# A change to a kernel

A Trainium2 kernel in Tile. Each change is traced through the code before it is run; then its result is given, and at the end why.

## The inputs

From the reference program:

~~~python
D_MODEL = 1024
BATCH = 1
SEQ = 512
DEPTH = 1
PLE_DIM = 256
EPS = 1e-6
SSD_HEADDIM = 64
SSD_INNER = D_MODEL
SSD_HEADS = SSD_INNER // SSD_HEADDIM
SSD_GROUPS = 2
SSD_STATE = 128
SSD_CONV = 4
SSD_CHUNK = 128
SSD_CONV_CH = SSD_INNER + 2 * SSD_GROUPS * SSD_STATE
CONF_CH = D_MODEL
CONF_KERNEL = 31
OFF_XBC = SSD_INNER
OFF_DT = OFF_XBC + SSD_CONV_CH
OFF_GLU = OFF_DT + SSD_HEADS
OFF_GATE = OFF_GLU + 2 * CONF_CH
N_IN = OFF_GATE + 2 * D_MODEL
N_GROUPS = 4
EXPERTS_PER_GROUP = 8
N_EXPERTS = N_GROUPS * EXPERTS_PER_GROUP
TOP_K = 2
D_EXPERT = 512
MOE_BLOCK = 256
kernel_name = 'hybrid_ssd_conformer_hmoe_block'
~~~

The reference program's inputs, by name, type and shape:

~~~text
x: float32 [1, 512, 1024]
p: float32 [1, 1, 512, 256]
norm_mix_g: float32 [1, 1024]
w_in: float32 [1, 1024, 6672]
ssd_conv_w: float32 [1, 4, 1536]
ssd_conv_b: float32 [1, 1536]
ssd_dt_bias: float32 [1, 16]
ssd_a_log: float32 [1, 16]
ssd_d: float32 [1, 16]
ssd_norm_g: float32 [1, 1024]
w_ssd_out: float32 [1, 1024, 1024]
conf_dw_w: float32 [1, 31, 1024]
conf_dw_b: float32 [1, 1024]
conf_ln_g: float32 [1, 1024]
conf_ln_b: float32 [1, 1024]
w_conf_out: float32 [1, 1024, 1024]
w_o: float32 [1, 1024, 1024]
norm_ffn_g: float32 [1, 1024]
router_group_w: float32 [1, 1024, 4]
router_group_b: float32 [1, 4]
router_expert_w: float32 [1, 1024, 32]
router_expert_b: float32 [1, 32]
expert_w_gate: float32 [1, 32, 1024, 512]
expert_w_up: float32 [1, 32, 1024, 512]
expert_w_down: float32 [1, 32, 512, 1024]
norm_ple_g: float32 [1, 1024]
w_ple_gate: float32 [1, 1024, 1024]
w_ple_proj: float32 [1, 256, 1024]
final_norm_g: float32 [1024]
~~~

## The kernel

This version passes the check below. Parts that the changes do not touch are left out, as marked.

~~~python
from collections import defaultdict
import math
from contextlib import ExitStack
import concourse.bass as bass
import concourse.tile as tile
from concourse import mybir
from concourse._compat import with_exitstack
F32 = mybir.dt.float32
F32R = mybir.dt.float32r
BF = mybir.dt.bfloat16
I32 = mybir.dt.int32
AF = mybir.ActivationFunctionType
# ... lines 13 to 45 left out
GROUPS = []
CAP = []
for _g in PLAN:
    GROUPS.append([])
    for _t in _g.split():
# ... lines 51 to 55 left out
        GROUPS[-1].append(_q)
# ... lines 57 to 69 left out
    0.0, 1.5, 0.5, 1.0, 2.5], lna=[1.0, 2.0, 1.0, 1.5, 2.0, 2.5, 1.5, 2.5], ln2=2.5, lnr=3.0, ln3=[3.5, 3.5,
    4.5, 5.0, 5.5, 5.5, 5.5, 6.0])
_o = 0
for _n, _w in (("slot", 2 * SL), ("desc", PER), ("sel", NEXP), ("rank", 2 * NEXP), ("addv", NEXP),
               ("eid", 1), ("cap", NEXP), ("cap0", NEXP), ("i2", SL)):
    _CST[_n] = (_o, _w)
    _o += _w
NCST = _o
class Parts:
    def __init__(self, tiles, n):
        self.tiles = tiles
        self.n = n
    def __getitem__(self, i):
        t = self.tiles[i[1] // self.n]
        return t[i[0], i[2]] if self.n == 1 else t[i[0], i[1] % self.n, i[2]]
class Timed:
    def __init__(self, eng, clock, cost):
        self.eng = eng
        self.clock = clock
        self.cost = cost
    def __getattr__(self, name):
        f = getattr(self.eng, name)
        def call(*a, **k):
            o = k["out"] if "out" in k else a[0] if a else None
            if o is not None and hasattr(o, "shape"):
                n = 1
                for v in o.shape[1:]:
                    n *= v
                self.clock[0] += self.cost(n, name)
            return f(*a, **k)
        return call
class Core:
    def __init__(self, nc):
        self.nc = nc
        self.pe = [0.0]
        self.dve = [0.0]
        self.vector = Timed(nc.vector, self.dve, lambda n, f: n / 960 + (0.13 if f == "scalar_tensor_tensor" else 0.07))
        self.tensor = Timed(nc.tensor, self.pe, lambda n, f: max(0.107, n / 2350))
    def __getattr__(self, name):
        return getattr(self.nc, name)
@with_exitstack
def tile_hybrid(ctx: ExitStack, tc: tile.TileContext, x, p, chan, rowv, rows, cst, w_in, w_ssd, w_conf, w_o,
                rw, eg, eu, ed, w_pg, w_pp, out, dbg=None):
    nc = Core(tc.nc)
    sb = ctx.enter_context(tc.tile_pool(name="sb", bufs=1))
    ps = ctx.enter_context(tc.tile_pool(name="ps", bufs=1, space=bass.MemoryType.PSUM))
    dr = ctx.enter_context(tc.tile_pool(name="dr", bufs=1, space=bass.MemoryType.DRAM))
    ctx.enter_context(tc.manual_schedule())
    def st(shape, dt, tag, bufs=1):
        return sb.tile(shape, dt, name=tag, tag=tag, bufs=bufs)
    def acc():
        return ps.tile([128, 512], F32, name="acc", tag="acc", bufs=6)
    def acc2():
        return ps.tile([128, 512], F32, name="acc2", tag="acc2", bufs=2)
    def mm(o, a, b, start, stop):
        nc.tensor.matmul(o, a, b, start=start, stop=stop)
        if b.dtype == F32:
            nc.pe[0] += max(0.1, 3 * o.shape[-1] / 2370)
    chv = st([128, NCHAN], F32, "chan")
    nc.gpsimd.dma_start(chv, chan)
    def ch(n, i, w=1):
        o = _CH[n][0]
        return chv[:, o + i:o + i + w]
    rwv = st([128, rowv.shape[1]], F32, "rowv")
    nc.gpsimd.dma_start(rwv, rowv.to_broadcast([128, rowv.shape[1]]))
    ident = st([128, 128], F32, "ident")
    nc.gpsimd.memset(ident, 0.0)
    nc.gpsimd.affine_select(out=ident, in_=ident, compare_op=OP.not_equal, fill=1.0, base=0,
                            pattern=[[-1, 128]], channel_multiplier=1)
    tri = st([128, 128], F32, "tri")
    nc.gpsimd.memset(tri, 1.0)
    nc.gpsimd.affine_select(out=tri, in_=tri, compare_op=OP.is_ge, fill=0.0, base=0,
                            pattern=[[1, 128]], channel_multiplier=-1)
    ones = st([128, 128], F32, "ones")
    nc.gpsimd.memset(ones, 1.0)
    identr = st([128, 128], F32R, "identr")
    nc.vector.tensor_copy(identr, ident)
    negm = st([128, 128], F32, "k2", 4)
    nc.gpsimd.memset(negm, 0.0)
    nc.gpsimd.affine_select(out=negm, in_=negm, compare_op=OP.is_ge, fill=-1e30, base=0,
# ... lines 150 to 155 stand in the diff
        x = st([128, w], F32, "rsx", 2)
        nc.vector.tensor_scalar(x, ss, 1.0 / n, EPS, op0=OP.mult, op1=OP.add)
        return x
    def rstd_of(x, w):
        i = st([128, w], I32, "rsi")
        nc.vector.tensor_scalar(i, x.bitcast(I32), 1, None, op0=OP.logical_shift_right)
        nc.vector.tensor_scalar(i, i, -1.0, 1597463007.0, op0=OP.mult, op1=OP.add)
        nc.vector.tensor_scalar(x, x, -0.5, None, op0=OP.mult)
        r = st([128, w], F32, "rst", 3)
        y = i.bitcast(F32)
        t = st([128, w], F32, "rsx", 2)
        for _ in range(3):
            if w == 1:
                nc.vector.scalar_tensor_tensor(t, y, x, y, op0=OP.mult, op1=OP.mult)
            else:
                nc.vector.tensor_mul(t, y, y)
                nc.vector.tensor_mul(t, t, x)
            nc.vector.scalar_tensor_tensor(r, t, 1.5, y, op0=OP.add, op1=OP.mult)
            y = r
        return r
    def split_t(dsth, dstl, src, g):
        if g is not None:
            nc.scalar.activation(dsth, src, AF.Copy, scale=g)
            nc.vector.scalar_tensor_tensor(dstl, src, g, dsth, op0=OP.mult, op1=OP.subtract)
        else:
            nc.scalar.copy(dsth, src)
            nc.vector.tensor_sub(dstl, src, dsth)
    pend = {}
    def page(shape, dt, key):
        v = pend.pop(key, None)
        if v is None:
            v = st([128, 4 * T], dt, "w", PAGES)
            pend[key] = v[:, 2 * T:]
            v = v[:, :2 * T]
        return v.rearrange("p (a b) -> p a b", b=shape[2]) if len(shape) == 3 else v
    def pages(n, dt):
        k = object()
        return Parts([page([128, 2, T], dt, k) for _ in range(n)], 2)
    al = slice(None)
    LAG = TUNE["lag"]
    LEAD = TUNE["lead"]
    units = []
    loads = []
    jobs = defaultdict(list)
    state = {"pairs": 0, "n": 0, "load": 0, "room": 4, "split": 0, "lo": 0, "credit": 0, "top": 0}
    def load(src, wide):
        loads.append(dict(src=src, wide=wide))
        return loads[-1]
    def unit(src, mms, cost=0.0, plain=False):
        srcs = [] if src is None else src if isinstance(src, list) else [src]
        units.append(dict(lds=[load(s, plain) for s in srcs], mms=mms, cost=cost, plain=plain))
        return len(units) - 1
    def job(n, f, *a):
        jobs[n].append((f, a))
    tasks = []
    def task(early, late, cost, f, *a):
        tasks.append((early, late, cost, f, a))
    def pump():
        while state["load"] < len(loads):
            ld = loads[state["load"]]
            if state["room"] <= (1 if ld["wide"] else 0):
                return
            src = ld["src"]()
            if ld["wide"]:
                state["room"] -= 2
                ld["t"] = st([128] + list(src.shape[1:]), F32, "w", PAGES)
            else:
                state["room"] -= 1
                ld["t"] = page([128] + list(src.shape[1:]), F32, "raw")
            nc.sync.dma_start(ld["t"], src)
            state["load"] += 1
    def free(n):
        state["room"] += n
    def split_hi():
        n = state["split"]
        if n >= len(units):
            return False
        u = units[n]
        if u["lds"] and not u["plain"]:
            ld = u["lds"][0]
# ... lines 236 to 241 left out
            u["wh"], u["wl"] = [page(list(u["raw"].shape), F32R, n) for _ in range(2)]
# ... lines 243 to 245 left out
    def split_lo():
# ... lines 247 to 250 left out
        u = units[n]
# ... lines 252 to 264 left out
    def fill_pe(n, room):
        while room > 0:
            t = min((t for t in tasks if t[0] <= n), key=lambda t: t[1], default=None)
            if t is None:
# ... lines 269 to 273 left out
    def after(u):
# ... lines 275 to 279 left out
        while True:
            t = min((t for t in tasks if t[0] <= n), key=lambda t: t[1], default=None)
            if t is None or (state["credit"] <= 0 and t[1] > n):
# ... lines 283 to 286 left out
    def step():
# ... lines 288 to 296 left out
        u = units[n]
# ... lines 298 to 301 left out
        elif u["mms"] is not None:
            u["mms"](u["wh"], u["wl"])
        after(u)
    def run(upto=None):
        while state["n"] < (len(units) if upto is None else upto):
            step()
# ... lines 308 to 321 left out
    def tokproj(key, w, ah, alo, n, done=None, pre=None):
        first = None
        for kb in range(4):
            def mms(wh, wl, kb=kb):
                if kb == 0:
                    P[key, n] = [acc() for _ in range(NT)]
                for c in range(NT):
# ... lines 329 to 335 left out
                    if kb == 3 and done is not None:
                        done(c)
            if kb == 3 and pre is not None:
                pre()
            i = unit(block(w, kb * 256, 256, n * 512, 512), mms)
            first = i if first is None else first
        return first
    xl, xn = [Parts([page([128, D], F32, "x") for _ in range(NT)], 1) for _ in range(2)]
# ... lines 344 to 366 left out
    cj = [None] * KD
# ... lines 368 to 391 left out
    live = [0]
# ... lines 393 to 434 left out
    def xbc(j):
# ... lines 436 to 453 left out
        def trans():
            if not xs:
                xs.extend(pages(2, F32) for _ in range(2))
# ... lines 457 to 476 left out
        pt = [None, None]
# ... lines 478 to 510 left out
        pt = acc()
# ... lines 512 to 520 left out
    def dt1():
# ... lines 522 to 525 left out
        nc.vector.tensor_add(raw, p2[:, :64].rearrange("p (c n) -> p c n", n=16), rwv[:, None, 0:16].to_broadcast(W))
# ... lines 527 to 532 left out
    def dt2():
# ... lines 534 to 551 left out
        nc.vector.scalar_tensor_tensor(dta, dt, -1.0, S["ea"][:, None, :].to_broadcast(W), op0=OP.mult, op1=OP.mult)
# ... lines 553 to 595 left out
    C = [dict() for _ in range(NT)]
# ... lines 597 to 604 left out
    def ssd_decay(c, q):
        cs = slice(c * 128, (c + 1) * 128)
        pg = acc()
        mm(pg, identr, negr[:, None, :].to_broadcast([128, 4, 128]), True, False)
        for i in range(4):
            hh = 4 * q + i
            mm(pg[:, i * 128:(i + 1) * 128], S["sl"][:, hh:hh + 1].to_broadcast([48, 128]), S["hm"][:, cs],
# ... lines 612 to 617 left out
    def ssd_mix(c, q):
        m = C[c]["m", q]
        g = q // 2
        nc.vector.tensor_tensor(m, m, C[c]["cb"][:, g:g + 1, :].to_broadcast([128, 4, 128]), op=OP.mult)
# ... lines 622 to 628 left out
    def ssd_skip(c):
        y = st([128, D], F32, "k4", 2)
        for g in range(2):
            gs = slice(g * 512, (g + 1) * 512)
            nc.vector.tensor_tensor(r3(y[:, gs]), r3(xs[g][al, c, al]),
                                    rwv[:, 32 + 8 * g:40 + 8 * g, None].to_broadcast(B8), op=OP.mult)
# ... lines 635 to 656 left out
    def ssd_carry(c, g):
# ... lines 658 to 662 left out
        else:
            nw = prev[g]
            nc.vector.tensor_tensor(r3(nw), r3(nw), S["cd"][:, c, g * 8:(g + 1) * 8, None].to_broadcast(B8), op=OP.mult)
# ... lines 666 to 681 left out
        pt = acc()
# ... lines 683 to 744 left out
    at = {}
    n = 0
    for w in seq:
        at[w] = n
# ... lines 749 to 784 left out
    def ln2():
# ... lines 786 to 788 left out
        nc.vector.tensor_tensor(t, ident[:, None, :].to_broadcast(w), r[:, :, None].to_broadcast(w), op=OP.mult)
# ... lines 790 to 823 left out
        pt = []
# ... lines 825 to 861 left out
    def p_tr(k):
        pt = acc()
        for c in range(NT):
            nc.tensor.transpose(pt[:, c * 128:(c + 1) * 128], pj["p"][:, c, k * 128:(k + 1) * 128], ident)
        if k == 0:
            pj["h"], pj["l"] = [page([128, 2, T], F32R, "ph") for _ in range(2)]
# ... lines 868 to 879 left out
    NO = len(units)
# ... lines 881 to 883 left out
    NB = len(units)
# ... lines 885 to 890 left out
    def rout_load():
        gf = st([128, D], F32, "bt")
        nc.gpsimd.dma_start(gf, rows[0:1, :].to_broadcast([128, D]))
# ... lines 894 to 896 left out
    def rout_scale():
        rws = R["rws"]
        nc.vector.tensor_tensor(rws, rws, ch("ffng", 0, KD)[:, :, None].to_broadcast([128, KD, 36]), op=OP.mult)
# ... lines 900 to 907 left out
        pt = acc()
# ... lines 909 to 952 left out
    def small(shape):
        n = 1
        for v in shape[1:]:
            n *= v
        b = next(b for b in banks if b[1] + n <= 512)
        v = b[0][:shape[0], b[1]:b[1] + n]
        b[1] += n
        if len(shape) == 3:
            v = v.rearrange("p (a b) -> p a b", b=shape[2])
        elif len(shape) == 4:
            v = v.rearrange("p (a b c) -> p a b c", b=shape[2], c=shape[3])
# ... lines 964 to 988 left out
    GW = {gi: QS * len(g) for gi, g in enumerate(GROUPS)}
# ... lines 990 to 994 left out
    def gu_unit(gi, q, i, kp):
        quad = GROUPS[gi][q]
        def mms(ws):
            if kp == 0:
                PG[gi, q, i] = acc()
            for kk in range(4):
                k = 4 * kp + kk
                strips(PG[gi, q, i], XT[gi, k // 2][:, k % 2, q * QS:(q + 1) * QS], [w[:, kk, :] for w in ws], quad,
                       k == 0, k == KD - 1)
        return unit([lambda b=m[0]: weights((eg, eu)[i], b)[:, 4 * kp:4 * kp + 4, :] for m in quad], mms, BT["mm"],
                    True)
    def d_unit(gi, q, fp):
        quad = GROUPS[gi][q]
# ... lines 1008 to 1025 left out
        pt = acc()
# ... lines 1027 to 1030 left out
        HT[gi, q] = t
    def one_hot(gi):
        if gi == 0:
            G["ohs"] = st([128, 2, NT, 2 * QS], F32R, "w", PAGES)
        return G["ohs"][:, gi % 2]
    def hot(gi, q):
        if q == 0:
            G["oh", gi] = one_hot(gi)
        for b, j0, ns in GROUPS[gi][q]:
            r = ns * ST
            o = q * QS + j0 * ST
            nc.vector.tensor_tensor(G["oh", gi][:, :, o:o + r], cs_("slot")[:, None, :r].to_broadcast([128, NT, r]),
                                    R["pos"][:, :, b:b + 1].to_broadcast([128, NT, r]), op=OP.is_equal)
    def hot_first(c):
        if c == 0:
            G["oh", 0] = one_hot(0)
        w = [128, 4, 2 * ST]
        nc.vector.tensor_tensor(G["oh", 0][:, c].rearrange("p (j s) -> p j s", s=2 * ST),
                                cs_("slot")[:, None, :2 * ST].to_broadcast(w),
                                R["pos"][:, c, :4, None].to_broadcast(w), op=OP.is_equal)
    def disp_mm(gi, kp, pt, a):
        w = GW[gi]
        for kk in range(2):
            k = 2 * kp + kk
            for c in range(NT):
                mm(pt[:, kk * w:(kk + 1) * w], R[("u2h", "u2l")[a]][:, c, k * 128:(k + 1) * 128],
                   G["oh", gi][:, c, :w], a == 0 and kk == 0 and c == 0, a == 1 and kk == 1 and c == NT - 1)
    def disp_out(gi, kp, pt):
        w = GW[gi]
        t = st([128, 2, w], F32, "cj", 9)
        nc.scalar.copy(t, pt[:, :2 * w].rearrange("p (k s) -> p k s", k=2))
        XT[gi, kp] = t
    def disp(gi, kp):
        pt = acc()
        for a in range(2):
            disp_mm(gi, kp, pt, a)
        disp_out(gi, kp, pt)
    def back(gi, q):
        oh = G["oh", gi]
        po = acc()
        for c in range(NT):
            mm(po[:, c * 128:(c + 1) * 128], oh[:, c, q * QS:(q + 1) * QS], identr, True, True)
        t = st([128, T], F32R, "glu", 3)
        nc.scalar.copy(t, po)
        G["oht", gi, q] = t
        pg = acc()
        for c in range(NT):
            for a in range(2):
                mm(pg[:, :NEXP], oh[:, c, q * QS:(q + 1) * QS], R["gat"][:, c, a], c == 0 and a == 0,
                   c == NT - 1 and a == 1)
        gt = st([128, 1], F32, "gt", 4)
        for b, j0, ns in GROUPS[gi][q]:
            for j in range(j0, j0 + ns):
                js = slice(j * ST, (j + 1) * ST)
                nc.vector.tensor_copy(gt[js], pg[js, b:b + 1])
        G["gt", gi, q] = gt
    def y_hi(gi, q, n):
        if n == 0:
            G["y", gi, q] = [st([128, D], F32R, t, b) for t, b in ((("ct", 1), ("btok", 1)), (("k4", 2), ("bt", 1)))[q]]
        ns = slice(n * 512, (n + 1) * 512)
        nc.scalar.activation(G["y", gi, q][0][:, ns], PY[gi, q][n], AF.Copy, scale=G["gt", gi, q])
    def y_lo(gi, q, n):
        a, b = G["y", gi, q]
        ns = slice(n * 512, (n + 1) * 512)
        nc.vector.scalar_tensor_tensor(b[:, ns], PY[gi, q][n], G["gt", gi, q], a[:, ns], op0=OP.mult, op1=OP.subtract)
    def combine(gi, c, n):
        po = acc()
        nq = len(GROUPS[gi])
        for q in range(nq):
            for a in range(2):
                mm(po, G["oht", gi, q][:, c * 128:(c + 1) * 128], G["y", gi, q][a][:, n * 512:(n + 1) * 512],
                   q == 0 and a == 0, q == nq - 1 and a == 1)
        hv = hh_["h"][:, c, n * 512:(n + 1) * 512]
        nc.vector.tensor_add(hv, hv, po)
    def p_unit(n):
        def mms(wh, wl):
            for c in range(NT):
                p_mm(c, wh, wl)
                p_out(n, c)
        return unit(lambda: w_pp.rearrange("(k p) n -> p k n", p=128)[:, :, n * 512:(n + 1) * 512], mms, 5.5)
# ... lines 1111 to 1122 stand in the diff
            for k in range(2):
                job(first - 3 + k, p_tr, k)
            job(first - 2, free, 2)
            job(first - 2, free, -8)
        for q in range(len(g)):
            for kp in range(2):
                for i in range(2):
                    u = gu_unit(gi, q, i, kp)
            job(u - 1, hid_act, gi, q)
            job(u, hid_mul, gi, q)
            job(u, fill_now, BT["fill"][0])
            job(u, hid_tr, gi, q)
            job(u, fill_now, BT["fill"][1])
            if last:
                job(u - 1, free, -2)
            for f in range(2):
                u = d_unit(gi, q, f)
            task(combined, u - 1, 1.4, back, gi, q)
            if last:
                job(u - 1, free, -2)
            for n in range(2):
                job(u, y_hi, gi, q, n)
                job(u, y_lo, gi, q, n)
        if last:
            for n in range(2):
                for c in range(NT):
                    job(u, combine, gi, c, n)
# ... lines 1150 to 1156 stand in the diff
            job(o, hot, gi + 1, q)
        for kp in range(4):
            task(o + 1, u, 0.115 * 16, disp, gi + 1, kp)
    for i in range(3):
        unit(None, None)
    NC = len(units)
    E = {}
    def e_sq(c, n):
        hv = hh_["h"][:, c, n * 512:(n + 1) * 512]
        j = st([128, 512], BF, "k2", 4)
        nc.scalar.activation(j, hv, AF.Square, accum_out=E["ss"][:, c, n:n + 1])
    def e_rstd(cs):
        t = st([128, len(cs)], F32, "dt")
        nc.vector.scalar_tensor_tensor(t, E["ss"][:, cs[0]:cs[-1] + 1, 1], 1.0 / D, E["x"][:, cs[0]:cs[-1] + 1],
                                       op0=OP.mult, op1=OP.add)
        return rstd_of(t, len(cs))
    def e_ms():
        E["x"] = st([128, NT], F32, "dtA")
        nc.vector.tensor_scalar(E["x"], E["ss"][:, :, 0], 1.0 / D, EPS, op0=OP.mult, op1=OP.add)
    def e_all():
        e_ms()
        E["r"] = st([128, NT], F32, "et")
        nc.vector.tensor_scalar(E["r"], e_rstd(range(NT)), 0.5, None, op0=OP.mult)
    def e_tr(k):
        if k == 0:
            E["h"] = st([128, KD, T], F32R, "uh")
            E["l"] = st([128, KD, T], F32R, "ul")
        pt = acc()
        for c in range(NT):
            nc.tensor.transpose(pt[:, c * 128:(c + 1) * 128], hh_["h"][:, c, k * 128:(k + 1) * 128], ident)
        split_t(E["h"][:, k, :], E["l"][:, k, :], pt, ch("pleg", k))
    def e_mm(o, c, k, wh, wl):
        cs = slice(c * 128, (c + 1) * 128)
        mm(o, E["h"][:, k, cs], wh, k == 0, False)
        mm(o, E["h"][:, k, cs], wl, False, False)
        mm(o, E["l"][:, k, cs], wh, False, k == KD - 1)
    def e_gate(c, n, pt, cols=slice(0, 512)):
        sg = st([128, T], F32, "k2", 4)[:, cols]
        nc.scalar.activation(sg, pt, AF.Tanh, scale=E["r"][:, c:c + 1])
        nc.vector.scalar_tensor_tensor(sg, sg, 1.0, pj["o", n, c // 2][:, c % 2, cols], op0=OP.add, op1=OP.mult)
        hv = hh_["h"][:, c, n * 512 + cols.start:n * 512 + cols.stop]
        nc.vector.tensor_add(hv, hv, sg)
    def e_gain(c):
        E["o", c] = page([128, D], F32, "eo")
        ns = slice(0, 512)
        nc.gpsimd.tensor_mul(E["o", c][:, ns], hh_["h"][:, c, ns], E["gf"][:, ns])
    def e_out(c, r):
        o = E["o", c]
        for n in range(2):
            ns = slice(n * 512, (n + 1) * 512)
            if n == 0:
                nc.scalar.activation(o[:, ns], o[:, ns], AF.Copy, scale=r)
            else:
                nc.vector.scalar_tensor_tensor(o[:, ns], hh_["h"][:, c, ns], r, E["gf"][:, ns], op0=OP.mult,
                                               op1=OP.mult)
            if c == NT - 1:
                nc.sync.dma_start(out[c * 128:(c + 1) * 128, ns], o[:, ns])
        if c < NT - 1:
            nc.sync.dma_start(out[c * 128:(c + 1) * 128, :], o)
    def e_unit(n, kb):
        def first(wh, wl):
            if kb == 0:
                P["pg", 0] = [acc() for _ in range(NT)]
            for c in range(NT):
                for kk in range(2):
                    e_mm(P["pg", 0][c], c, 2 * kb + kk, wh[:, kk, :], wl[:, kk, :])
        def second(wh, wl):
            E["w", kb] = wh, wl
            if kb < 3:
                return
            def prod(c, cols):
                pt = acc()[:, cols]
                for k in range(KD):
                    wh, wl = E["w", k // 2]
                    e_mm(pt, c, k, wh[:, k % 2, cols], wl[:, k % 2, cols])
                return pt
            al_ = slice(0, 512)
            for c in (0, 1):
                e_gate(c, 1, prod(c, al_))
                e_sq(c, 1)
            pt = prod(2, al_)
            r = e_rstd([0, 1])
            e_out(0, r[:, 0:1])
            e_gate(2, 1, pt)
            e_sq(2, 1)
            e_out(1, r[:, 1:2])
            hs = [(cols, prod(3, cols)) for cols in (slice(0, 256), slice(256, 512))]
            e_gate(3, 1, hs[0][1], hs[0][0])
            r2 = e_rstd([2])
            e_gate(3, 1, hs[1][1], hs[1][0])
            e_sq(3, 1)
            e_out(2, r2)
            e_out(3, e_rstd([3]))
        return unit(lambda: w_pg.rearrange("(k p) n -> p k n", p=128)[:, 2 * kb:2 * kb + 2, n * 512:(n + 1) * 512], first if n == 0 else second)
    NE = len(units)
    for n in range(2):
        for kb in range(4):
            e_unit(n, kb)
    for c in range(NT):
        job(NE + 4, lambda c=c: e_gate(c, 0, P["pg", 0][c]))
        job(NE + 5, e_gain, c)
        job(NE + 5, e_sq, c, 0)
    job(NE + 5, e_ms)
    pump()
    first_norm()
    split()
    split()
    state["top"] = len(units) - 1
    run(NB)
    h = hh_["h"]
# ... lines 1267 to 1272 stand in the diff
        return
    W4 = [128, NT, NGRP]
    W8 = [128, NT, PER]
    W48 = [128, NT, NGRP, PER]
    R["u2h"] = st([128, NT, D], F32R, "uh")
    R["u2l"] = st([128, NT, D], F32R, "ul")
    nc.vector.scalar_tensor_tensor(R["x"], R["ss"][:, :, 1], 1.0 / D, R["x"], op0=OP.mult, op1=OP.add)
    rs = rstd_of(R["x"], NT)
    def half(t, c, n):
        return t[:, c].rearrange("t (k p) -> t k p", k=KD)[:, :, n * 64:(n + 1) * 64]
    for n in range(2):
        for c in range(NT):
            nc.scalar.activation(half(R["u2h"], c, n), R["g", c, n].rearrange("t (k p) -> t k p", k=KD), AF.Copy,
                                 scale=rs[:, c:c + 1])
    def u2_lo(n, c):
        t = R.pop(("g", c, n)).rearrange("t (k p) -> t k p", k=KD)
        nc.vector.scalar_tensor_tensor(half(R["u2l"], c, n), t, rs[:, c:c + 1], half(R["u2h"], c, n),
                                       op0=OP.mult, op1=OP.subtract)
    lg = small([128, NT, 36])
    nc.vector.tensor_tensor(lg, R["pl"][:, :NT * 36].rearrange("p (c n) -> p c n", n=36),
                            rs[:, :, None].to_broadcast([128, NT, 36]), op=OP.mult)
    nc.vector.tensor_tensor(lg, lg, rwv[:, None, 48:84].to_broadcast([128, NT, 36]), op=OP.add)
    desc = cs_("desc")[:, None, :]
    def argmax1(v, n):
        w = [128, NT, n]
        mx_ = small([128, NT, 1])
        nc.vector.tensor_reduce(mx_, v, axis=AX.X, op=OP.max)
        e = small(w)
        nc.vector.tensor_tensor(e, v, mx_.to_broadcast(w), op=OP.is_equal)
        nc.vector.tensor_tensor(e, e, desc[:, :, PER - n:].to_broadcast(w), op=OP.mult)
        m2 = small([128, NT, 1])
        nc.vector.tensor_reduce(m2, e, axis=AX.X, op=OP.max)
        nc.vector.tensor_tensor(e, e, m2.to_broadcast(w), op=OP.is_equal)
        return mx_, e
    gl = lg[:, :, 0:NGRP]
    gm, gs = argmax1(gl, NGRP)
    ge = small(W4)
    nc.vector.tensor_sub(ge, gl, gm.to_broadcast(W4))
    nc.scalar.activation(ge, ge, AF.Exp)
    gsb = gs[:, :, :, None].to_broadcast(W48)
    t48 = small(W48)
    nc.vector.tensor_tensor(t48, lg[:, :, NGRP:].rearrange("p c (g i) -> p c g i", i=PER), gsb, op=OP.mult)
    ein = small(W8)
    nc.vector.tensor_reduce(ein, t48.rearrange("p c g i -> p c i g"), axis=AX.X, op=OP.add)
    m1v, s1h = argmax1(ein, PER)
    ein2 = small(W8)
    nc.vector.scalar_tensor_tensor(ein2, s1h, -1e38, ein, op0=OP.mult, op1=OP.add)
    m2v, s2h = argmax1(ein2, PER)
    ex = small([128, NT, 1])
    nc.vector.tensor_sub(ex, m2v, m1v)
    nc.scalar.activation(ex, ex, AF.Exp)
    a8 = small(W8)
    nc.vector.tensor_add(a8, s1h, s2h)
    asg = st([128, NT, NEXP], BF, "dtx", 4)
    nc.vector.tensor_tensor(asg.rearrange("p c (g i) -> p c g i", i=PER), a8[:, :, None, :].to_broadcast(W48), gsb,
                            op=OP.mult)
    pp = acc()
    for c in range(NT):
        o = pp[:, c * NEXP:(c + 1) * NEXP]
        mm(o, CS["tri"], asg[:, c, :], True, c == 0)
        for b in range(c):
            mm(o, CS["ones"], asg[:, b, :], False, b == c - 1)
    pw = st([128, NT, 2 * NEXP], F32, "cb", 2)
    posr = pw[:, :, :NEXP]
    nc.vector.tensor_mul(posr, pp[:, :NT * NEXP].rearrange("p (c e) -> p c e", e=NEXP), asg)
    R["pos"] = posr
    for c in range(NT):
        hot_first(c)
    for i in range(2 * NT):
        u2_lo(i // NT, i % NT)
    N2 = 2 * NEXP
    def order0():
        pc = acc()
        for c in range(NT):
            mm(pc[:, :NEXP], CS["ones"], asg[:, c, :], c == 0, c == NT - 1)
        R["pc"] = pc
    def order1():
        val = small([128, NEXP])
        nc.vector.scalar_tensor_tensor(val, R["pc"][:, :NEXP], float(NEXP), cs_("addv"), op0=OP.mult, op1=OP.add)
        vs = small([N2, NEXP])
        nc.vector.tensor_mul(vs, val[:N2], cs_("sel")[:N2])
        col = small([N2, 1])
        nc.vector.tensor_reduce(col, vs, axis=AX.X, op=OP.add)
        nc.vector.tensor_scalar(vs, val[:N2], col, None, op0=OP.is_gt)
        key = small([N2, 1])
        nc.vector.tensor_reduce(key, vs, axis=AX.X, op=OP.add)
        perm = small([N2, N2])
        nc.vector.tensor_scalar(perm, cs_("rank")[:N2], key, None, op0=OP.is_equal)
        R.update(col=col, perm=perm)
    def order2():
        pe_ = acc()
        mm(pe_[:, :NEXP], cs_("eid")[:NEXP].to_broadcast([NEXP, 128]), R["perm"][:NEXP, :NEXP], True, True)
        mm(pe_[:, NEXP:2 * NEXP], R["col"][:NEXP].to_broadcast([NEXP, 128]), R["perm"][:NEXP, :NEXP], True, True)
        R["pe"] = pe_
    def order3():
        eidf = small([128, NEXP])
        nc.vector.tensor_copy(eidf, R["pe"][:, :NEXP])
        eid = st([1, NEXP], I32, "wd")
        nc.vector.tensor_copy(eid, eidf[0:1])
        over = small([128, NEXP])
        nc.vector.tensor_sub(over, R["pe"][:, NEXP:2 * NEXP], cs_("cap"))
        R.update(eid=eid, eidf=eidf, over=over)
    def order4():
        gp = small([128, NT, 1])
        nc.vector.tensor_reduce(gp, ge, axis=AX.X, op=OP.add)
        nc.vector.reciprocal(gp, gp)
        den = small([128, NT, 1])
        nc.vector.tensor_scalar(den, ex, 1.0, None, op0=OP.add)
        nc.vector.reciprocal(den, den)
        w1 = small([128, NT, 1])
        nc.vector.tensor_mul(w1, den, gp)
        w2 = small([128, NT, 1])
        nc.vector.tensor_mul(w2, w1, ex)
        g8 = small(W8)
        nc.vector.tensor_tensor(g8, s1h, w1.to_broadcast(W8), op=OP.mult)
        nc.vector.tensor_tensor(ein2, s2h, w2.to_broadcast(W8), op=OP.mult)
        nc.vector.tensor_add(g8, g8, ein2)
        nc.vector.tensor_tensor(pw[:, :, NEXP:].rearrange("p c (g i) -> p c g i", i=PER),
                                g8[:, :, None, :].to_broadcast(W48), gsb, op=OP.mult)
    def order5():
        pt = acc()
        for c in range(NT):
            nc.tensor.transpose(pt[:N2, c * 128:(c + 1) * 128], pw[:, c, :], ident)
        pwt = st([N2, T], F32, "k2", 4)
        nc.scalar.copy(pwt, pt[:N2])
        R["pwt"] = pwt
    def order6():
        po = acc()
        for c in range(NT):
            mm(po[:, c * N2:(c + 1) * N2], R["pwt"][:, c * 128:(c + 1) * 128], R["perm"], True, True)
        R["po"] = po
    def order7():
        pov = R["po"][:, :NT * N2].rearrange("p (c n) -> p c n", n=N2)
        pos = small([128, NT, NEXP])
        nc.vector.tensor_copy(pos, pov[:, :, :NEXP])
        R["pos"] = pos
        gat = st([128, NT, 2, NEXP], F32R, "cb", 2)
        nc.vector.tensor_copy(gat[:, :, 0], pov[:, :, NEXP:])
        nc.vector.tensor_sub(gat[:, :, 1], pov[:, :, NEXP:], gat[:, :, 0])
        R["gat"] = gat
    def order8():
        ext = small([128, NEXP])
        nc.vector.tensor_scalar(ext, R["over"], 0.0, None, op0=OP.is_gt)
        for i in range(1, T // SL):
            nc.vector.scalar_tensor_tensor(ext, R["over"], 32.0 * SL * i, ext, op0=OP.is_gt, op1=OP.add)
        tot = small([128, 1])
        nc.vector.tensor_reduce(tot, ext, axis=AX.X, op=OP.add)
        ntot = st([1, 1], I32, "cd")
        nc.vector.tensor_copy(ntot, tot[0:1])
        icnt = small([128, 1])
        nc.vector.memset(icnt, 0.0)
        R.update(ext=ext, ntot=ntot, icnt=icnt)
    state["top"] = NE
    for i, f in enumerate((order0, order4, order1, order2, order3, order5, order6, order7, order8)):
        job(NB + (i + 1) // 2, f)
    pts = [acc() for _ in range(4)]
    for a in range(2):
        for k in range(4):
            disp_mm(0, k, pts[k], a)
    for k in range(4):
        disp_out(0, k, pts[k])
# ... lines 1434 to 1440 stand in the diff
    with tc.For_i(0, n_ext):
        bank = [st([128, 512], F32, "k2", 4), 0]
        banks.append(bank)
        cum = ext
        for sft in (1, 2, 4, 8, 16):
            nx_ = small(W32)
            nc.vector.tensor_copy(nx_[:, :sft], cum[:, :sft])
            nc.vector.tensor_add(nx_[:, sft:], cum[:, sft:], cum[:, :NEXP - sft])
            cum = nx_
        cpr = small(W32)
        nc.vector.tensor_sub(cpr, cum, ext)
        sel = small(W32)
        nc.vector.tensor_scalar(sel, cpr, icnt, None, op0=OP.is_le)
        sl2 = small(W32)
        nc.vector.tensor_scalar(sl2, cum, icnt, None, op0=OP.is_gt)
        nc.vector.tensor_mul(sel, sel, sl2)
        nc.vector.tensor_mul(sl2, sel, eidf)
        ef = small([128, 1])
        nc.vector.tensor_reduce(ef, sl2, axis=AX.X, op=OP.add)
        ei_t = st([1, 1], I32, "ea")
        nc.vector.tensor_copy(ei_t, ef[0:1])
        ereg = nc.sync.value_load(ei_t, min_val=0, max_val=NEXP - 1)
        base = small([128, 1])
        nc.vector.tensor_mul(sl2, sel, cpr)
        nc.vector.tensor_reduce(base, sl2, axis=AX.X, op=OP.add)
        nc.vector.tensor_sub(base, icnt, base)
        nc.vector.tensor_mul(sl2, sel, cs_("cap0"))
        nc.vector.tensor_reduce(ef, sl2, axis=AX.X, op=OP.add)
        nc.vector.scalar_tensor_tensor(base, base, float(SL), ef, op0=OP.mult, op1=OP.add)
        t4 = st([128, NT, NEXP], F32, "k2", 4)
        pcol = small([128, NT])
        nc.vector.tensor_tensor(t4, pos, sel[:, None, :].to_broadcast([128, NT, NEXP]), op=OP.mult)
        nc.vector.tensor_reduce(pcol, t4, axis=AX.X, op=OP.add)
        nc.vector.tensor_scalar(pcol, pcol, base, None, op0=OP.subtract)
        gcol = st([128, NT, 2], F32R, "nac")
        gc1 = small([128, NT])
        for a in range(2):
            nc.vector.tensor_tensor(t4, gat[:, :, a], sel[:, None, :].to_broadcast([128, NT, NEXP]), op=OP.mult)
            nc.vector.tensor_reduce(gc1, t4, axis=AX.X, op=OP.add)
            nc.vector.tensor_copy(gcol[:, :, a], gc1)
        oh = st([128, NT, SL], F32R, "m", 2)
        for c in range(NT):
            nc.vector.tensor_scalar(oh[:, c, :], cs_("slot")[:, :SL], pcol[:, c:c + 1], None, op0=OP.is_equal)
        xt = st([128, KD, 2, 2, SL // 2], F32R, "k4", 2)
        for k in range(KD):
            pt = acc()
            for a, u in enumerate((R["u2h"], R["u2l"])):
                for c in range(NT):
                    mm(pt[:, a * SL:(a + 1) * SL], u[:, c, k * 128:(k + 1) * 128], oh[:, c, :], c == 0, c == NT - 1)
            x_ = xt[:, k]
            nc.scalar.copy(x_.rearrange("p h a s -> p a h s"),
                           pt[:, :2 * SL].rearrange("p (a h s) -> p a h s", a=2, s=SL // 2))
        po = acc()
        for c in range(NT):
            mm(po[:SL, c * 128:(c + 1) * 128], oh[:, c, :], identr, True, True)
        oht = st([SL, T], F32R, "glu", 3)
        nc.scalar.copy(oht, po[:SL])
        pg = acc()
        for c in range(NT):
            mm(pg[:SL, :2], oh[:, c, :], gcol[:, c, :], c == 0, c == NT - 1)
        gt = st([SL, 1], F32, "gt", 4)
        nc.vector.tensor_copy(gt, pg[:SL, 0:1])
        nc.vector.tensor_add(gt, gt, pg[:SL, 1:2])
        def piece(w, shape, r0):
            t = st(shape, F32, "k4", 2)
            v = w[bass.ds(ereg, 1)].rearrange("o a n -> (o a) n")
            v = v.rearrange("(k p) n -> p k n", p=128) if w is ed else v.rearrange("(p k) n -> p k n", p=128)
            nc.sync.dma_start(t, v[:, r0:r0 + shape[1], :])
            v = t.rearrange("p k n -> p (k n)")
            r = []
            for i in range(2):
                a = st([128, 512], F32R, "cj", 9)
                nc.scalar.copy(a, v[:, i * 512:(i + 1) * 512])
                b = st([128, 512], F32R, "cj", 9)
                nc.vector.tensor_sub(b, v[:, i * 512:(i + 1) * 512], a)
                r.append((a, b))
            return r
        gu = []
        for w in (eg, eu):
            o = acc()
            for q in range(4):
                for kk, (wh, wl) in enumerate(piece(w, [128, 2, DE], 2 * q)):
                    k = 2 * q + kk
                    a = xt[:, k].rearrange("p h a s -> p (h a s)")
                    mm(o, a, wh, k == 0, False)
                    mm(o, a, wl, False, k == KD - 1)
            t = st([128, DE], F32, "k2", 4)
            nc.scalar.copy(t, o)
            gu.append(t)
        pt = acc()
        for i, v in enumerate(gu):
            for f in range(4):
                mm(pt[:, i * 256 + f * 64:i * 256 + (f + 1) * 64], v[:, f * 128:(f + 1) * 128], cs_("i2"), True, True)
        hd = st([128, 4, SL], F32, "k2", 4)
        nc.scalar.activation(hd, pt[:, :256].rearrange("p (f s) -> p f s", s=SL), AF.Silu)
        nc.vector.tensor_mul(hd, hd, pt[:, 256:].rearrange("p (f s) -> p f s", s=SL))
        hs = st([128, 4, 128], F32R, "m", 2)
        nc.scalar.copy(hs[:, :, :SL], hd)
        nc.vector.tensor_sub(hs[:, :, SL:], hd, hs[:, :, :SL])
        py = [acc2(), acc2()]
        for f in range(4):
            for n, (wh, wl) in enumerate(piece(ed, [128, 1, D], f)):
                mm(py[n], hs[:, f, :], wh, f == 0, False)
                mm(py[n], hs[:, f, :], wl, False, f == 3)
        tb = st([SL, D], F32, "bt")
        s2 = st([SL, D], F32, "k4", 2)
        for n in range(2):
            ns = slice(n * 512, (n + 1) * 512)
            nc.scalar.copy(tb[:, ns], py[n][SL:])
            nc.vector.tensor_add(s2[:, ns], py[n][:SL], tb[:, ns])
        ya = st([SL, D], F32R, "ct")
        nc.scalar.activation(ya, s2, AF.Copy, scale=gt)
        yb = st([SL, D], F32R, "btok")
        nc.vector.scalar_tensor_tensor(yb, s2, gt, ya, op0=OP.mult, op1=OP.subtract)
        for c in range(NT):
            for n in range(2):
                po = acc()
                for i, y in enumerate((ya, yb)):
                    mm(po, oht[:, c * 128:(c + 1) * 128], y[:, n * 512:(n + 1) * 512], i == 0, i == 1)
                hv = h[:, c, n * 512:(n + 1) * 512]
# ... lines 1561 to 1566 stand in the diff
        return
    E["ss"] = st([128, NT, 2], F32, "ss", 2)
    E["gf"] = st([128, D], F32, "bt")
    nc.gpsimd.dma_start(E["gf"], rows[1:2, :].to_broadcast([128, D]))
    for k in range(4):
        e_tr(k)
        if k < 3:
            split()
    for k in range(4, KD):
        job(NE + k // 2 - 2, e_tr, k)
    for c in range(NT):
        for n in range(2):
            job(NE + 1 + c // 2, e_sq, c, n)
    job(NE + 3, e_all)
    state["top"] = len(units) - 1
    run()
_INS = ["x", "p", "chan", "rowv", "rows", "cst", "w_in", "w_ssd_out", "w_conf_out", "w_o", "rw", "eg", "eu", "ed",
        "w_ple_gate", "w_ple_proj"]
def layout(i):
    import numpy as np
    def cols(v, w):
        v = np.asarray(v)
        return v.reshape(-1, 128, *v.shape[1:]).swapaxes(0, 1).reshape(128, w)
    a = {}
    a["x"] = np.asarray(i["x"])[0]
    a["p"] = np.asarray(i["p"])[0, 0]
    parts = [("mix", i["norm_mix_g"][0]), ("c4w", np.asarray(i["ssd_conv_w"])[0].T), ("c4b", i["ssd_conv_b"][0]),
             ("ssdg", i["ssd_norm_g"][0]), ("dww", np.asarray(i["conf_dw_w"])[0].T), ("dwb", i["conf_dw_b"][0]),
             ("lng", i["conf_ln_g"][0]), ("lnb", i["conf_ln_b"][0]), ("pleg", i["norm_ple_g"][0]),
             ("ffng", i["norm_ffn_g"][0])]
    a["chan"] = np.concatenate([cols(v, _CH[n][1]) for n, v in parts], axis=1)
    a["rowv"] = np.concatenate([np.asarray(i[n])[0] for n in ("ssd_dt_bias", "ssd_a_log", "ssd_d", "router_group_b",
                                                             "router_expert_b")])[None]
    a["rows"] = np.stack([np.asarray(i["norm_ffn_g"])[0], np.asarray(i["final_norm_g"])])
    e32 = np.arange(NEXP)
    p64 = np.arange(2 * NEXP)
    c = np.zeros((128, NCST), a["x"].dtype)
    def put(n, v):
        o, w = _CST[n]
        c[:len(v), o:o + w] = v
    put("slot", np.tile(np.arange(1, 2 * SL + 1), (128, 1)))
    put("desc", np.tile(np.arange(PER, 0, -1), (128, 1)))
    put("sel", p64[:, None] % NEXP == e32[None])
    put("rank", np.where(p64[:, None] // NEXP == p64[None] // NEXP, np.array(RANK)[p64 % NEXP][None], -1))
    put("addv", np.tile(31 - e32 + np.where(e32 < NFIX, (NFIX - e32) * 65536, 0), (128, 1)))
    put("cap", np.tile([32 * (c + 1) - 0.5 + (65536 * (NFIX - b) if b < NFIX else 0) for b, c in enumerate(CAP)],
                       (128, 1)))
    put("cap0", np.tile(CAP, (128, 1)))
    r = np.arange(128)[:, None]
    put("i2", 32 * (r // 64) + r % 32 == np.arange(SL)[None])
    put("eid", p64[:, None] % NEXP)
    a["cst"] = c
    a["rw"] = np.concatenate([np.asarray(i["router_group_w"])[0], np.asarray(i["router_expert_w"])[0]], axis=1)
    for n, s in (("w_in", "w_in"), ("w_ssd_out",) * 2, ("w_conf_out",) * 2, ("w_o",) * 2, ("eg", "expert_w_gate"),
                 ("eu", "expert_w_up"), ("ed", "expert_w_down"), ("w_ple_gate",) * 2, ("w_ple_proj",) * 2):
        a[n] = np.asarray(i[s])[0]
    return {n: np.ascontiguousarray(a[n]) for n in _INS}
def kernel(**inputs):
    import concourse.bacc as bacc
    from concourse.bass_utils import run_bass_kernel_spmd
    arrays = layout(inputs)
    nc = bacc.Bacc("TRN2", target_bir_lowering=False, num_devices=1)
    args = [nc.dram_tensor(n, arrays[n].shape, mybir.dt.from_np(arrays[n].dtype), kind="ExternalInput").ap()
            for n in _INS]
    args.append(nc.dram_tensor("out", (T, D), F32, kind="ExternalOutput").ap())
    with tile.TileContext(nc) as tc:
        tile_hybrid(tc, *args)
    r = run_bass_kernel_spmd(nc, [arrays], core_ids=[0])
    return r.results[0]["out"].reshape(1, T, D)
~~~

## The check

Each version is built for the chip and then run in the instruction-level simulator with its race detector on. The run must end, and the outputs must be finite and agree with the reference within bounds. A version can fail by a data race, a semaphore race, a deadlock, NaN or inf, wrong values, a read of memory that it has not written, or a refusal by the build. The simulator fills memory that was never written with NaN and refuses most reads of bytes that still belong to an earlier tile. Tile gives a tile its slot at its first write; tiles of one tag take their slots in the order in which the code first writes them, while other ready work may be reordered; a deadlock over slots is found when the kernel is built. The race detector takes semaphore waits and drains, with what follows from them, as order. Queue order serves between TensorE's matmuls and transposes, except in the row-tile case below; on another engine it does not order a compute instruction's write after an earlier compute instruction's read, whatever the distance. It also counts as data races, when nothing orders them, two engines on one PSUM bank and 32-partition quadrant, reads included; two matmuls from different row tiles of one tiling mode into one bank and quadrant; and two Pool instructions in which different Q7 cores both read or both write the same 16 partitions, the cores being counted from each operand's start partition. A wait on an engine's compute instruction covers its earlier compute instructions. Most reads of SBUF or PSUM bytes last written under another tensor's name are refused, padding included.

## Change 1, to the kernel above

~~~diff
--- before.py
+++ after.py
@@ -150,6 +150,10 @@
                             pattern=[[1, 128]], channel_multiplier=-1)
     negr = st([128, 128], F32R, "negr")
     nc.vector.tensor_copy(negr, negm)
+    def warm(n):
+        pt = acc()
+        for _ in range(n):
+            nc.tensor.matmul(pt, identr, identr[:, None, :].to_broadcast([128, 4, 128]), start=True, stop=True)
     def junk():
         return st([128, D], BF, "k2", 4)
     def mean_sq(ss, n, w):
@@ -1111,12 +1115,14 @@
     def fill_now(room):
         fill_pe(state["n"], room)
     combined = NB + 4
+    NL = None
     for gi, g in enumerate(GROUPS):
         last = gi == len(GROUPS) - 1
         first = len(units)
         if last:
             for n in range(2):
                 p_unit(n)
+            NL = len(units)
             job(first - 6, free, -2)
             job(first - 5, p_load)
             job(first - 5, free, -2)
@@ -1150,7 +1156,7 @@
             continue
         for n in range(2):
             for c in range(NT):
-                task(u + 1, u + 5, 0.23 * 2 * len(g), combine, gi, c, n)
+                task(u + 1, u + (5 if gi < len(GROUPS) - 2 else 2), 0.23 * 2 * len(g), combine, gi, c, n)
         combined = u + 5
         o = first + (BT["late"][0] if gi == 0 else BT["late"][1])
         for q in range(len(GROUPS[gi + 1])):
@@ -1267,6 +1273,7 @@
     rout_tr(NT - 1, 1)
     for c in (2, 3):
         rout_mm(c, 1)
+    warm(21)
     if dbg == "h1":
         for c in range(NT):
             nc.sync.dma_start(out[c * 128:(c + 1) * 128, :], h[:, c, :])
@@ -1434,7 +1441,7 @@
         if k % 2:
             step()
             step()
-    run(NC)
+    run(NL)
     W32 = [128, NEXP]
     ext, ntot, icnt, eidf, pos, gat = (R[n] for n in ("ext", "ntot", "icnt", "eidf", "pos", "gat"))
     n_ext = nc.values_load(ntot, min_val=0, max_val=T * 2 // SL + NEXP)
@@ -1561,6 +1568,7 @@
                 nc.vector.tensor_add(hv, hv, po)
         nc.vector.tensor_scalar(icnt, icnt, 1.0, None, op0=OP.add)
     banks.remove(bank)
+    run(NC)
     if dbg == "moe":
         for c in range(NT):
             nc.sync.dma_start(out[c * 128:(c + 1) * 128, :], h[:, c, :])
~~~

### Trace

1. Hunks in order.
 - (a) `warm(n)` takes one `acc` tile (6 slots) and issues n matmuls of `identr` by a broadcast of `identr`.
 - (b) `NL = None`, then `NL = len(units)` after the two `p_unit`s of the last group.
 - (c) The late bound of the next-to-last group's `combine` tasks falls from u+5 to u+2.
 - (d) `warm(21)` after the last `rout_mm`.
 - (e) `run(NL)` replaces `run(NC)` before the overflow loop.
 - (f) `run(NC)` follows `banks.remove(bank)`. The last group's gate/up/down units thus run after the `For_i`.

2. `warm` operands. lhsT is F32R [128,128], rhs is [128,4,128], out is [128,512] fp32: 2048 bytes, one bank. `ssd_decay` prints the same form: `mm(pg, identr, negr[:, None, :].to_broadcast([128, 4, 128]), True, False)`. `identr` is written by `nc.vector.tensor_copy(identr, ident)` under its own tag, and `back` still uses it later. All 21 matmuls have start=True on the full array, so nothing accumulates. They stay on one queue, where the PSUM page of the Trainium skill says matmuls complete in program order.

3. Does the unread `pt` pin an `acc` slot? Its only accessors are matmuls, so it is released after the 21st. `R["pl"]` may sit in `acc` (its allocation is left out), but it is read by the `lg` line, on VectorE, which does not wait for `warm`. The later `pp` and the four `pts` come after the release in code order. `warm` also adds about 21 × 0.218 = 4.6 µs to the Python PE clock. Whatever hidden code does with that can move tasks, within their bounds.

4. Indices. For the next-to-last group let u be its last `d_unit`. The last group has first = u+1, p_units u+1 and u+2, and NL = u+3. `while state["n"] < upto` runs u+2 and stops. `order8`, which sets `ntot`, `ext` and `icnt`, sits at NB + 9//2 = NB+4, before the final group's p_units, since group 0's units come after NB and a later group follows. The keys of `R` exist before the loop.

5. Could the next-to-last group's combines slip past the loop? That would hold `ct`, `btok` and `bt` (one slot each), which the loop writes as `ya`, `yb` and `tb`: a cycle. The tasks have early u+1 and late u+2. `after` stops only on `credit <= 0 and t[1] > n`; at n = u+2 a late of u+2 does not satisfy `t[1] > n`, so all eight are issued. With the old u+5 they could have remained. The remaining lines of `after` are left out, but the printed test closes this one.

6. What does stay live across the loop? `disp(last, kp)` has late u, so four `XT` tiles of tag `cj` are written before the loop and read by `gu_unit` after it. That leaves 9 − 4 = 5 slots. A `piece` writes a, b, a, b: four tiles, read by the matmuls that follow at once. The next piece's first tile takes the fifth and its second waits for a release by a matmul earlier in code. No cycle.

7. Other loop tags.
 - `k2` (4): bank, then `t4`, which is finished before the two `gu` tiles, then `hd`: at most 4. Before NL the last group has issued no `hid_act`, and `pwt` was consumed by `order6`.
 - `k4` (2): `xt` plus one piece or `s2`; the earlier y pair was released by step 5.
 - `glu`, `gt`: the last group's `back` has early `combined` = u+5 > u+2, so it comes after the loop. The earlier `oht` and `gt` are finished.
 - `m`: `oh` and `hs`. The tag of `HT` is left out, but the earlier `HT` were read by d_units already run.

8. Do bytes needed after the loop survive? `G["ohs"]` and prefetched weights are `w` pages, a tag the loop never allocates. `gat` is in `cb`, also unused inside. `R["u2h"]` and `R["u2l"]` give way to `E["h"]` and `E["l"]` only after `run(NC)`. The p_unit results already had to survive the loop before.

9. After the loop the last group's y tiles take `ct` and `btok` once the loop's are released; `E["gf"]`, in `bt`, is first written after `run(NC)` has issued the last combines. Is the sum altered? `h` gets the same addends through VectorE adds, with the overflow part earlier; only rounding moves. `banks.remove(bank)` precedes `run(NC)`, and the last group's printed jobs call no `small`.

10. Weighing. The riskiest access is the loop's first write of the single-slot `bt`, `ct` and `btok`, closed by the u+2 bound against `t[1] > n`; next is `XT` held in `cj`, closed by five slots against four. Unseen tags and the scheduling clocks leave some doubt. The forecast is a pass.

Verdict before the run: it passes the check (chance of passing: 84 in 100).

### Result

The version deadlocked.

~~~text
DeadlockException: Deadlock detected!
Tile cj_7702 (needed by I-7541, BassTileLoopBlock from kernel.py::1448) is waiting for a slot of tag 'cj' (without tag= or offset=, a tile's tag is its name) of pool 'sb' (bufs=9); only 4 of that tag's slots are held (by cj_7057, cj_7083, cj_7213, cj_7232), but this control-flow block can't start until as many are free as its body uses.
If the tiles on a line above must be live at the same time, raise bufs= for their tag or give some of them another tag.
  line 1640, in kernel: with tile.TileContext(nc) as tc:
~~~

## Trying a fix

The message says that the `For_i` block cannot start until as many `cj` slots are free as its body uses, and four of nine are held. Step 6 counted those four, but wrongly let the body recycle the other five. Each `piece` writes four `cj` tiles and the body calls it twelve times, 48 tiles, so it uses all nine slots. The held ones are evidently the four `XT` tiles that `disp` writes for the last group, late bound `u`. Their readers, that group's `gu_unit`s, come only with `run(NC)` after the loop. Moving `run(NC)` behind the loop, with `run(NL)` before it, set this off. The repair tried here leaves no `XT` live at loop entry. Issuing the last `disp` calls after the loop needs no extra SBUF; their `oh` and `u2h`/`u2l` inputs survive it.

~~~diff
--- before.py
+++ after.py
@@ -1163,5 +1163,6 @@
             job(o, hot, gi + 1, q)
         for kp in range(4):
-            task(o + 1, u, 0.115 * 16, disp, gi + 1, kp)
+            if gi < len(GROUPS) - 2:
+                task(o + 1, u, 0.115 * 16, disp, gi + 1, kp)
     for i in range(3):
         unit(None, None)
@@ -1569,4 +1570,6 @@
         nc.vector.tensor_scalar(icnt, icnt, 1.0, None, op0=OP.add)
     banks.remove(bank)
+    for kp in range(4):
+        disp(len(GROUPS) - 1, kp)
     run(NC)
     if dbg == "moe":
~~~

No `XT` tile is live when the loop starts, so all nine `cj` slots can be free. The four `disp` calls stand before `run(NC)`, hence before the first reader, and `uh`, `ul` and `ohs` are not rewritten until later. The risks are a second tag, such as `k2`, `k4` or `acc`, held at loop entry and hidden by the first message, and tasks shifted by the Python clocks. The printed uses show no such holder, so a pass is likely. Chance of passing: 80 in 100.

The patched version passed the check.

The patched version passed, which confirms that `cj` blocked the loop and that no second holder stood behind it; it was not run on a chip. It cures the fault for the check: no last-group `XT` tile lives across `For_i`. It gives up only issuing the last group's `disp` as fill work before the loop. The body's demand, "uses all nine slots", is inferred from 48 tiles; the message shows only that it exceeds five.

## Why change 1 failed

The rule comes from the message: a control-flow block "can't start until as many are free as its body uses". The free slots for the body of `tc.For_i(0, n_ext)` are counted as a whole before it starts, not one write at a time. The loop waited for tiles whose release waited for matmuls behind the loop.

In the original kernel `run(NC)` stood before the loop, so those tiles had been read by then.

On a chip. The build stops while the instructions are being ordered, so no program exists and nothing reaches a chip.

The trace in hindsight. Step 6 went wrong. It counted rightly the slots left, then concluded "The next piece's first tile takes the fifth and its second waits for a release by a matmul earlier in code. No cycle." That counted the slots tile by tile, as for straight-line code, without asking what must be free before the loop block starts.

The printed code held what was needed: `XT[gi, kp] = t` before the loop, its reader in `gu_unit` after it, and two `st([128, 512], F32R, "cj", 9)` inside `piece`, reached 24 times each. With the block rule, any tag shared between the body and a tile live across it needs its slots counted for the whole body.

Step 10 repeated the error as "closed by five slots against four". Step 7 tested `k2` and `k4` partly by order inside the body, also the weaker test, though the pass of the patched version shows that neither tag blocked the loop. Step 5's bound on the `combine` tasks holds.

To carry over. When work is moved from before a Tile loop to after it, list each tile written before the loop and still read after it but not used in its body, and check that its tag leaves free all the slots the loop body uses. The block needs them free before it starts, so a release inside the body cannot supply a slot that the block needs in order to start.
